# Tensor-engine loop for the query projection chunks between the unnormalised chunks and the start of attention

A Trainium2 kernel in raw Bass, reviewed for correctness before it was run.

## The reference

~~~python
import jax
import jax.numpy as jnp
from jax import lax
import numpy as np
D_MODEL = 1024
BATCH = 1
SEQ = 256
DEPTH = 2
DEC_BATCH = 8
DEC_SEQ = 8
PAST_LEN = 1024
PAGE_SIZE = 128
N_META = 16
N_HEADS = 16
N_KV_HEADS = 2
HEAD_DIM = D_MODEL // N_HEADS
GROUP = N_HEADS // N_KV_HEADS
ATT_W = N_HEADS * HEAD_DIM
KV_W = N_KV_HEADS * HEAD_DIM
WINDOW = 128
BLOCK = 128
ATT_SCALE = HEAD_DIM ** -0.5
REC_W = 5 * D_MODEL // 4
REC_BLOCKS = 16
REC_BW = REC_W // REC_BLOCKS
CONV_W = 4
LRU_C = 8.0
D_FF = 3 * D_MODEL
N_EXPERTS = 8
TOP_K = 2
EXPERT_FF = 3 * D_MODEL // 2
N_DENSE = (DEPTH + 1) // 2
N_MOE = DEPTH // 2
IN_SIZES = (ATT_W, KV_W, KV_W, REC_W, REC_W, D_MODEL, D_MODEL)
IN_W = sum(IN_SIZES)
RMS_EPS = 1e-6
kernel_name = 'hybrid_swa_sink_rglru_moe_step'
def rmsnorm(x, g):
    xf = x.astype(jnp.float32)
    y = xf * lax.rsqrt(jnp.mean(xf * xf, axis=-1, keepdims=True) + RMS_EPS)
    return (y * g.astype(jnp.float32)).astype(x.dtype)
def swiglu(h, w_gate, w_up, w_down):
    return (jax.nn.silu(h @ w_gate) * (h @ w_up)) @ w_down
def moe_ffn(h, w_router, b_router, w_gate, w_up, w_down):
    logits = (h @ w_router).astype(jnp.float32) + b_router.astype(jnp.float32)
    top_v, top_i = lax.top_k(logits, TOP_K)
    top_w = jax.nn.softmax(top_v, axis=-1)
    combine = jnp.sum(jax.nn.one_hot(top_i, N_EXPERTS, dtype=jnp.float32) * top_w[..., None], axis=-2)
    out = jnp.zeros_like(h)
    for e in range(N_EXPERTS):
        out = out + combine[..., e:e + 1].astype(h.dtype) * swiglu(h, w_gate[e], w_up[e], w_down[e])
    return out
def sink_softmax(s, mask, sinks):
    s = jnp.where(mask, s, -jnp.inf)
    sk = sinks[:, :, None, None]
    m = jnp.maximum(jnp.max(s, axis=-1, keepdims=True), sk)
    p = jnp.exp(s - m)
    return p / (jnp.sum(p, axis=-1, keepdims=True) + jnp.exp(sk - m))
def banded_window_attention(q, k, v, sinks):
    b, l = q.shape[0], q.shape[1]
    pad = (-l) % BLOCK
    lp = l + pad
    nb = lp // BLOCK
    def to_blocks(t, *tail):
        return jnp.pad(t, ((0, 0), (pad, 0), (0, 0), (0, 0))).reshape(b, nb, BLOCK, *tail)
    qb = to_blocks(q, N_KV_HEADS, GROUP, HEAD_DIM)
    kb = to_blocks(k, N_KV_HEADS, HEAD_DIM)
    vb = to_blocks(v, N_KV_HEADS, HEAD_DIM)
    def with_prev(t):
        prev = jnp.concatenate([jnp.zeros_like(t[:, :1]), t[:, :-1]], axis=1)
        return jnp.concatenate([prev, t], axis=2)
    kk = with_prev(kb)
    vv = with_prev(vb)
    qpos = jnp.arange(lp).reshape(nb, BLOCK) - pad
    kpos = qpos[:, :1] - BLOCK + jnp.arange(2 * BLOCK)[None, :]
    d = qpos[:, :, None] - kpos[:, None, :]
    mask = (kpos[:, None, :] >= 0) & (d >= 0) & (d <= WINDOW)
    s = jnp.einsum('bnqkgd,bnskd->bnkgqs', qb, kk, preferred_element_type=jnp.float32) * ATT_SCALE
    p = sink_softmax(s, mask[:, None, None], sinks.reshape(N_KV_HEADS, GROUP).astype(jnp.float32))
    o = jnp.einsum('bnkgqs,bnskd->bnqkgd', p.astype(vv.dtype), vv)
    o = o.reshape(b, lp, ATT_W)[:, pad:]
    return o, k[:, -WINDOW:], v[:, -WINDOW:]
def cached_window_attention(q, k, v, cache_k, cache_v, sinks):
    b, s_new = q.shape[0], q.shape[1]
    kk = jnp.concatenate([cache_k.astype(k.dtype), k], axis=1)
    vv = jnp.concatenate([cache_v.astype(v.dtype), v], axis=1)
    qpos = PAST_LEN + jnp.arange(s_new)
    kpos = PAST_LEN - WINDOW + jnp.arange(WINDOW + s_new)
    d = qpos[:, None] - kpos[None, :]
    mask = (d >= 0) & (d <= WINDOW)
    qg = q.reshape(b, s_new, N_KV_HEADS, GROUP, HEAD_DIM)
    s = jnp.einsum('bqkgd,bskd->bkgqs', qg, kk, preferred_element_type=jnp.float32) * ATT_SCALE
    p = sink_softmax(s, mask, sinks.reshape(N_KV_HEADS, GROUP).astype(jnp.float32))
    o = jnp.einsum('bkgqs,bskd->bqkgd', p.astype(vv.dtype), vv).reshape(b, s_new, ATT_W)
    return o, kk[:, -WINDOW:], vv[:, -WINDOW:]
def rglru_branch(xr, conv_prev, h_prev, pos, w_conv, b_conv, w_a, b_a, w_i, b_i, lam):
    b, l = xr.shape[0], xr.shape[1]
    xp = jnp.concatenate([conv_prev.astype(xr.dtype), xr], axis=1)
    xc = b_conv
    for j in range(CONV_W):
        xc = xc + xp[:, j:j + l] * w_conv[j]
    xb = xc.reshape(b, l, REC_BLOCKS, REC_BW)
    gate_a = jnp.einsum('blnc,ncd->blnd', xb, w_a).reshape(b, l, REC_W) + b_a
    gate_x = jnp.einsum('blnc,ncd->blnd', xb, w_i).reshape(b, l, REC_W) + b_i
    r = jax.nn.sigmoid(gate_a.astype(jnp.float32))
    i = jax.nn.sigmoid(gate_x.astype(jnp.float32))
    log_a = -LRU_C * r * jax.nn.softplus(-lam.astype(jnp.float32))
    a = jnp.exp(log_a)
    mult = jnp.where((pos == 0)[None, :, None], 1.0, jnp.sqrt(-jnp.expm1(2.0 * log_a)))
    bt = mult * i * xc.astype(jnp.float32)
    bt = bt.at[:, 0].add(a[:, 0] * h_prev.astype(jnp.float32))
    def combine(left, right):
        a_l, b_l = left
        a_r, b_r = right
        return a_l * a_r, a_r * b_l + b_r
    _, h = lax.associative_scan(combine, (a, bt), axis=1)
    h = h.astype(xr.dtype)
    return h, h[:, -1], xp[:, -(CONV_W - 1):]
def mixer_block(x, pos, attend, conv_prev, h_prev, p, l):
    b, n = x.shape[0], x.shape[1]
    hn = rmsnorm(x, p['ln_mix'][l])
    z = hn @ p['w_in'][l]
    offs = np.cumsum(IN_SIZES)[:-1].tolist()
    q, k, v, xr, yr, ga, gr = jnp.split(z, offs, axis=-1)
    q = q.reshape(b, n, N_HEADS, HEAD_DIM)
    k = k.reshape(b, n, N_KV_HEADS, HEAD_DIM)
    v = v.reshape(b, n, N_KV_HEADS, HEAD_DIM)
    att, k_state, v_state = attend(l, q, k, v, p['attn_sinks'][l])
    rec, h_last, conv_state = rglru_branch(
        xr, conv_prev, h_prev, pos, p['w_conv'][l], p['b_conv'][l], p['w_rg_a'][l], p['b_rg_a'][l],
        p['w_rg_i'][l], p['b_rg_i'][l], p['rg_lambda'][l])
    rec = rec * jax.nn.gelu(yr)
    merged = jax.nn.sigmoid(ga) * (att @ p['w_att_proj'][l]) + jax.nn.sigmoid(gr) * (rec @ p['w_rec_proj'][l])
    return x + merged @ p['w_out'][l], k_state, v_state, conv_state, h_last
def run_trunk(x, pos, attend, conv_prev, h_prev, p):
    ks, vs, cs, hs = [], [], [], []
    for l in range(DEPTH):
        x, k_s, v_s, c_s, h_s = mixer_block(x, pos, attend, conv_prev[l], h_prev[l], p, l)
        hf = rmsnorm(x, p['ln_ffn'][l])
        j = l // 2
        if l % 2 == 0:
            x = x + swiglu(hf, p['w_ffn_gate'][j], p['w_ffn_up'][j], p['w_ffn_down'][j])
        else:
            x = x + moe_ffn(hf, p['w_router'][j], p['b_router'][j], p['w_exp_gate'][j],
                            p['w_exp_up'][j], p['w_exp_down'][j])
        ks.append(k_s)
        vs.append(v_s)
        cs.append(c_s)
        hs.append(h_s)
    return rmsnorm(x, p['ln_final']), jnp.stack(ks), jnp.stack(vs), jnp.stack(cs), jnp.stack(hs)
def setup_inputs(seed: int = 0) -> dict:
    key = jax.random.key(seed)
    ks = jax.random.split(key, 40)
    f32 = jnp.float32
    def nrm(k, shape, scale):
        return jax.random.normal(k, shape, f32) * scale
    a0 = jax.random.uniform(ks[30], (DEPTH, REC_W), f32, minval=0.9, maxval=0.999)
    s0 = a0 ** (1.0 / LRU_C)
    return {
        'x_prompt': nrm(ks[0], (BATCH, SEQ, D_MODEL), 1.0),
        'x_sample': nrm(ks[1], (DEC_BATCH, DEC_SEQ, D_MODEL), 1.0),
        'cache_k': nrm(ks[2], (DEPTH, DEC_BATCH, WINDOW, N_KV_HEADS, HEAD_DIM), 1.0),
        'cache_v': nrm(ks[3], (DEPTH, DEC_BATCH, WINDOW, N_KV_HEADS, HEAD_DIM), 1.0),
        'state_conv': nrm(ks[4], (DEPTH, DEC_BATCH, CONV_W - 1, REC_W), 1.0),
        'state_rglru': nrm(ks[5], (DEPTH, DEC_BATCH, REC_W), 0.5),
        'meta_tokens': nrm(ks[6], (N_META, D_MODEL), 1.0),
        'ln_mix': 1.0 + nrm(ks[7], (DEPTH, D_MODEL), 0.02),
        'w_in': nrm(ks[8], (DEPTH, D_MODEL, IN_W), D_MODEL ** -0.5),
        'attn_sinks': nrm(ks[9], (DEPTH, N_HEADS), 0.5),
        'w_conv': nrm(ks[10], (DEPTH, CONV_W, REC_W), CONV_W ** -0.5),
        'b_conv': nrm(ks[11], (DEPTH, REC_W), 0.01),
        'w_rg_a': nrm(ks[12], (DEPTH, REC_BLOCKS, REC_BW, REC_BW), REC_BW ** -0.5),
        'b_rg_a': nrm(ks[13], (DEPTH, REC_W), 0.01),
        'w_rg_i': nrm(ks[14], (DEPTH, REC_BLOCKS, REC_BW, REC_BW), REC_BW ** -0.5),
        'b_rg_i': nrm(ks[15], (DEPTH, REC_W), 0.01),
        'rg_lambda': jnp.log(s0) - jnp.log1p(-s0),
        'w_att_proj': nrm(ks[16], (DEPTH, ATT_W, D_MODEL), ATT_W ** -0.5),
        'w_rec_proj': nrm(ks[17], (DEPTH, REC_W, D_MODEL), REC_W ** -0.5),
        'w_out': nrm(ks[18], (DEPTH, D_MODEL, D_MODEL), D_MODEL ** -0.5),
        'ln_ffn': 1.0 + nrm(ks[19], (DEPTH, D_MODEL), 0.02),
        'w_ffn_gate': nrm(ks[20], (N_DENSE, D_MODEL, D_FF), D_MODEL ** -0.5),
        'w_ffn_up': nrm(ks[21], (N_DENSE, D_MODEL, D_FF), D_MODEL ** -0.5),
        'w_ffn_down': nrm(ks[22], (N_DENSE, D_FF, D_MODEL), D_FF ** -0.5),
        'w_router': nrm(ks[23], (N_MOE, D_MODEL, N_EXPERTS), D_MODEL ** -0.5),
        'b_router': nrm(ks[24], (N_MOE, N_EXPERTS), 0.01),
        'w_exp_gate': nrm(ks[25], (N_MOE, N_EXPERTS, D_MODEL, EXPERT_FF), D_MODEL ** -0.5),
        'w_exp_up': nrm(ks[26], (N_MOE, N_EXPERTS, D_MODEL, EXPERT_FF), D_MODEL ** -0.5),
        'w_exp_down': nrm(ks[27], (N_MOE, N_EXPERTS, EXPERT_FF, D_MODEL), EXPERT_FF ** -0.5),
        'ln_final': 1.0 + nrm(ks[28], (D_MODEL,), 0.02),
    }
def reference(x_prompt, x_sample, cache_k, cache_v, state_conv, state_rglru, meta_tokens, ln_mix, w_in,
              attn_sinks, w_conv, b_conv, w_rg_a, b_rg_a, w_rg_i, b_rg_i, rg_lambda, w_att_proj, w_rec_proj,
              w_out, ln_ffn, w_ffn_gate, w_ffn_up, w_ffn_down, w_router, b_router, w_exp_gate, w_exp_up,
              w_exp_down, ln_final):
    p = dict(ln_mix=ln_mix, w_in=w_in, attn_sinks=attn_sinks, w_conv=w_conv, b_conv=b_conv, w_rg_a=w_rg_a,
             b_rg_a=b_rg_a, w_rg_i=w_rg_i, b_rg_i=b_rg_i, rg_lambda=rg_lambda, w_att_proj=w_att_proj,
             w_rec_proj=w_rec_proj, w_out=w_out, ln_ffn=ln_ffn, w_ffn_gate=w_ffn_gate, w_ffn_up=w_ffn_up,
             w_ffn_down=w_ffn_down, w_router=w_router, b_router=b_router, w_exp_gate=w_exp_gate,
             w_exp_up=w_exp_up, w_exp_down=w_exp_down, ln_final=ln_final)
    bp = x_prompt.shape[0]
    meta = jnp.broadcast_to(meta_tokens.astype(x_prompt.dtype)[None], (bp, N_META, D_MODEL))
    xp = jnp.concatenate([meta, x_prompt], axis=1)
    pos_p = jnp.arange(xp.shape[1])
    conv0 = jnp.zeros((DEPTH, bp, CONV_W - 1, REC_W), x_prompt.dtype)
    h0 = jnp.zeros((DEPTH, bp, REC_W), x_prompt.dtype)
    def attend_prompt(l, q, k, v, sinks):
        return banded_window_attention(q, k, v, sinks)
    y_p, new_k_prompt, new_v_prompt, new_conv_prompt, new_h_prompt = run_trunk(
        xp, pos_p, attend_prompt, conv0, h0, p)
    y_prompt = y_p[:, N_META:]
    pos_s = PAST_LEN + jnp.arange(x_sample.shape[1])
    def attend_sample(l, q, k, v, sinks):
        return cached_window_attention(q, k, v, cache_k[l], cache_v[l], sinks)
    y_sample, new_k_sample, new_v_sample, new_conv_sample, new_h_sample = run_trunk(
        x_sample, pos_s, attend_sample, state_conv, state_rglru, p)
    return (y_prompt, y_sample, new_k_prompt, new_v_prompt, new_conv_prompt, new_h_prompt,
            new_k_sample, new_v_sample, new_conv_sample, new_h_sample)
_drawn_inputs = setup_inputs
def setup_inputs(seed=0):
    import zlib
    import numpy as np
    out = dict(_drawn_inputs(seed))
    spreads = {}
    factors = {'attn_sinks': 4.426, 'b_rg_a': 6.026, 'b_rg_i': 8.0, 'ln_final': 2.727}
    for name, (base, spread) in spreads.items():
        noise = np.random.default_rng([zlib.crc32(name.encode()), seed]).standard_normal(out[name].shape)
        drawn = base * np.exp(spread * noise) if base else spread * noise
        out[name] = jnp.asarray(drawn.astype(out[name].dtype))
    for name, factor in factors.items():
        out[name] = (out[name] * factor).astype(out[name].dtype)
    return out
~~~

## The kernel before

This version failed with a data race:

~~~text
RaceCondition: Single-core race (core 0)
READ(wlo0_54) without proper synchronization with prior op WRITE(raw0_50) that updates raw_loaded0 to 80, but this READ only waited on raw_loaded0 >= 64. The prior op is SDMA packets on HWDGE queue of SP (qSPDynamicHW) engines 0,1,2,3,4,5,6,7,8,9,10,11,12,13,14,15 (#24 on engine 0).
Prior Instruction I-275 :  SP DMACopy out=[dt.float32@raw0_50_set:[[1024, 128], [1, 1024]], R64[SP_bcreg0_lo:SP_bcreg0_hi]] in=[dt.float32@w_mix_set:R[SP_tmp_273][[1024, 128], [1, 1024]], R64[SP_bcreg0_lo:SP_bcreg0_hi]] queue=qSPDynamicHW mode=Copy oob_is_err=True cce_op=AluOpType.bypass single_packet=False ant_dge_precooked=True  update:S[raw_loaded0]+=16
Current Instruction I-8181 :  PE Matmult out=[dt.float32@ps0_set:[[512, 128], [1, 336]]] in=[dt.float32r@xnh_62_set:[[2688, 128], [1, 336]], dt.float32r@wlo0_54_set:[[1024, 128], [1, 128]]] start_tensor_calc=False stop_tensor_calc=False tile_size=(128, 128) tile_position=(0, 0) 
~~~

Parts that the change does not touch are left out, as marked.

~~~python
from contextlib import ExitStack
import numpy as np
import concourse.bass as bass
from concourse import mybir
F32 = mybir.dt.float32
F32R = mybir.dt.float32r
I32 = mybir.dt.int32
U32 = mybir.dt.uint32
ALU = mybir.AluOpType
ACT = mybir.ActivationFunctionType
AX = mybir.AxisListType.X
P = 128
D = 1024
KD = D // P
META, SEQ, SB, SS = 16, 256, 8, 8
TP = META + SEQ
TS = SB * SS
T = TP + TS
WIN = 128
HD = 64
REC = 1280
KR = REC // P
CW = 4
EP = CW - 1 + SS
EXT = CW - 1 + TP + SB * EP
C = EXT - (CW - 1)
FF = 3072
KF = FF // P
EFF = 1536
NE = 8
SLOTS = 128
EPS = 1e-6
BASE_ADDR = 16512
NT, TR = 3, T // 3
CH = 8 * P
N_IN = 46
N_G, N_A, N_R, N_O = 8, 8, 10, 8
N_Q, N_MG = 20, 16
C_I, N_I = N_Q - 2, N_MG + 2
N_U = 12
C_G = N_Q + N_MG
C_Y = C_G + N_G
C_A = C_Y + KR
C_R = C_A + N_A
C_O = C_R + N_R
K1 = 6
SCANS = {0: (4, 5), 2: (6, 7), 3: (8, 9)}
REC_STEPS = {2: (0, 1, 2), 3: (3, 4), 4: (5, 6), 5: (7, 8), 6: (9,)}
N_MIX = N_IN + N_G + N_A + N_R + N_O
N_FFN = 3 * KF
N_EXP = 36
N_MOE = NE * N_EXP
BASE = [0, N_MIX + N_FFN]
RING = 4
N_BANKS = 6
MRING, MSPLIT, LEAD = 24, 8, 7
N_OWN, N_EARLY = 2, 18
N_NEXT = 4
NR = 6
N_WARM = (12, 18)
SC_BANK = [0, 1, 4, 5, 6, 7, 2, 3]
TOK_BANK = [2, 3, 4, 5, 6, 2]
DUMP = T
ATT_UNITS = [("A", 0), ("A", 1), ("A", 2), ("B", 0), ("B", 1), ("A", 3)] + [("B", u) for u in range(2, 8)] +\
    [("C", 0)] + [("D", u) for u in range(4)]
NU = len(ATT_UNITS)
ATT_W = {"A": 128, "B": 256, "C": 144, "D": 136}
ATT_N = {"A": 4, "B": 2, "C": 2, "D": 2}
CONV_AT = (3, 6, 9, 11, 13, 15, 17, 18)
SINK0 = {"A": 0, "B": 16, "C": 32, "D": 34}
CONST_SIZES = [("ident", 128), ("ones", 128), ("mA", 256), ("mB", 256), ("mC", 144), ("mD", 136),
               ("tri", 128), ("iota", 128), ("rank", 24), ("valid", 24)]
PAR_SIZES = [("ln_mix", 8), ("ln_ffn", 8), ("w_conv", 40), ("b_conv", 10), ("b_a", 10), ("b_i", 10),
# ... lines 74 to 80 left out
CONST, N_CONST = offsets(CONST_SIZES)
PAR, N_PAR = offsets(PAR_SIZES)
GATE_IN = [[0, 1], [0, 1, 2], [1, 2, 3], [2, 3, 4], [3, 4]]
STATE_IN = KR * (SB * 3 + SB)
STATE_OUT = KR * (3 + SB * 3 + 1 + SB)
def build_step(nc, w_mix, w_ffn, w_moe, x_in, consts_in, par_in, misc_in, state_in, kc_in, vc_in,
               o_y, o_kp, o_vp, o_ks, o_vs, o_state):
    with ExitStack() as ctx:
        slab = ctx.enter_context(nc.sbuf_tensor("slab", [P, 212800 // 4], F32))
# ... lines 90 to 99 left out
        whi = [at(f"whi{i}", [P, 8, P], F32R, 27136 + 4096 * i) for i in range(RING)]
        xnh = at("xnh", [P, KD, T], F32R, 43520)
        xnl = at("xnl", [P, KD, T], F32R, 54272)
        atth = at("atth", [P, KD, T], F32R, 156736)
        attl = at("attl", [P, KD, T], F32R, 65024)
# ... lines 105 to 107 left out
        R_, E_, XC_, I_ = 127808, 142208, 156736, 171136
# ... lines 109 to 160 left out
        tok_d = nc.dram_tensor("tok_d", [T + SLOTS, D], F32)
        ysum_d = nc.dram_tensor("ysum_d", [T + SLOTS, D], F32)
# ... lines 163 to 200 left out
        ps = [ctx.enter_context(nc.psum_tensor(f"ps{i}", [P, 512], F32)) for i in range(8)]
        def sem(name):
            return ctx.enter_context(nc.semaphore(name))
# ... lines 204 to 211 left out
        nt_done, xhi_done, xlo_done = sem("nt_done"), sem("xhi_done"), sem("xlo_done")
        x_added, z_evac = sem("x_added"), sem("z_evac")
        ext_history, ext_ready, conv_saved, xc_split = sem("ext_history"), sem("ext_ready"), sem("conv_saved"), sem("xc_split")
        gate_evac = sem("gate_evac")
# ... lines 216 to 278 left out
        def _(sy):
# ... lines 280 to 285 left out
            def stream(src, c0, n):
                first = 0
                if c0 == 0:
# ... lines 289 to 292 left out
                    sy.dma_start(misc[:, :], misc_in).then_inc(masks_loaded, 16)
                with sy.Fori(first // 4, n // 4) as i:
                    for j in range(4):
                        sy.wait_ge(pe_chunk, i * 4 + (c0 + j + 1 - RING))
# ... lines 297 to 314 left out
            n_turns = sy.value_load(nit[0:1, 1:2], min_val=N_MOE // MRING - 1, max_val=3 * N_MOE // MRING - 1)
            with sy.Fori(0, n_turns) as i:
                for j in range(MRING):
                    sy.wait_ge(mpe_chunk, i * MRING + (j + 1))
# ... lines 319 to 327 left out
        def _(pool):
# ... lines 329 to 336 left out
            for l in range(2):
                z0 = N_IN * l
                if l == 0:
                    pool.wait_ge(x_loaded[3], 16)
# ... lines 341 to 353 left out
                pool.tensor_copy(seqs(ext)[:, :, :, 0:3], stin[:, 0:240].rearrange("p (k b j) -> p k b j", k=KR, b=SB))\
                    .then_inc(ext_history, 1)
                pool.wait_ge(pe_chunk, BASE[l] + N_U)
                if l == 0:
                    pool.memset(vp[:, 2, :], 0.0).then_inc(v_zero, 1)
                pool.memset(vnew[:, :, :], 0.0).then_inc(v_zero, 1)
                pool.wait_ge(z_evac, z0 + 1)
                pool.wait_ge(kcache_loaded, 16 * (l + 1))
                pool.tensor_copy(kc[:, :, WIN:WIN + SS], qkx[:, 8, TP:T].rearrange("p (b s) -> p b s", b=SB))\
# ... lines 363 to 370 left out
                pool.wait_ge(k_ready, l + 1)
                pool.wait_ge(z_evac, z0 + 2)
                pool.dma_start(o_kp[l], qkx[:, 8, TP - WIN:TP]).then_inc(kv_out_done, 16)
                pool.dma_start(o_vp[l], qkx[:, 9, TP - WIN:TP]).then_inc(kv_out_done, 16)
# ... lines 375 to 426 left out
            n_rounds = pool.value_load(nit[0:1, 0:1], min_val=1, max_val=3)
            with pool.Fori(0, n_rounds) as r:
                for e in range(NE):
                    gather(e + 1, r)
# ... lines 431 to 458 left out
        def _(act):
# ... lines 460 to 499 left out
            for l in range(2):
                c0, u0 = BASE[l], NU * l
                root(2 * l)
                def project(m0, n, tile0):
                    with act.Fori(0, n // 4) as i:
                        for j in range(4):
                            c = c0 + m0 + j
                            hi(c + 2, i, 4)
                            act.wait_ge(pe_chunk, i * 4 + (c + 1))
                            copy(qkx[:, bass.ds(i * 4 + (tile0 + j), 1), :], ps[c % 2][:, 0:T]).then_inc(z_evac, 1)
                def exps(u):
                    kind, _ = ATT_UNITS[u]
# ... lines 512 to 527 left out
                def out(u):
                    act.wait_ge(pv_mm, u0 + u + 1)
                    dst, src = att_part(u)
                    copy(dst, src).then_inc(o_evac, 1)
                for j in range(N_U):
                    if l:
                        hi(c0 + j + 2)
# ... lines 535 to 538 left out
                    if 1 <= j <= KD:
                        act.wait_ge(nt_done, KD * l + j)
                        copy(xnh[:, j - 1, :], nt[:, j - 1, :]).then_inc(xhi_done, 1)
                    if l == 0 and j == KD + 1:
                        act.wait_ge(c_ready, 1)
                        nc.scalar.activation(sp_e[:, :], sp_e[:, :], ACT.Exp, scale=-1.0).then_inc(sp_exp, 1)
                act.wait_ge(z_evac, N_IN * l + N_U)
                project(N_U, 4, 0)
                act.wait_ge(vt_mm, l + 1)
                act.wait_ge(v_zero, l + 2)
# ... lines 549 to 552 left out
                for t in (4, 5):
# ... lines 554 to 557 left out
                    act.wait_ge(pe_chunk, c + 1)
                    copy(qkx[:, t, :], ps[c % 2][:, 0:T]).then_inc(z_evac, 1)
                for s in range(NU + 2):
                    c = c0 + C_I + s - 1
                    if 1 <= s <= N_I:
                        hi(c + 2)
# ... lines 564 to 567 left out
                    if 1 <= s <= N_I:
                        act.wait_ge(pe_chunk, c + 1)
                        if s >= 3:
                            copy(gates[:, s - 3, kept(l)], ps[c % 2][:, kept(l)]).then_inc(z_evac, 1)
                        else:
                            copy(qkx[:, 5 + s, :], ps[c % 2][:, 0:T]).then_inc(z_evac, 1)
                    if s + 1 < NU:
                        exps(s + 1)
                act.wait_ge(z_evac, N_IN * l + N_Q + N_MG)
                for j in range(N_G):
                    c = c0 + C_G + j
# ... lines 579 to 612 left out
                for j in range(N_A):
# ... lines 614 to 618 left out
                    if j in (1, 2):
                        if j == 1:
                            act.wait_ge(z_evac, N_IN * (l + 1))
                        half = slice(5 * (j - 1), 5 * j)
                        nc.scalar.activation(yr[:, half, kept(l)], yr[:, half, kept(l)], ACT.Gelu_apprx_tanh).then_inc(yr_ready, 1)
# ... lines 624 to 627 left out
                if l == 0:
# ... lines 629 to 640 left out
                    for j in range(4):
# ... lines 642 to 645 left out
                        if j % 2 == 0:
                            gate_silu(j // 2)
                    with act.Fori(0, KF // 2 - 1) as i:
                        for j in range(4):
                            hi(f0 + 4 + j + 2, i, 4)
# ... lines 651 to 696 left out
            def expert(e, r):
# ... lines 698 to 727 left out
                for h in range(2):
# ... lines 729 to 733 left out
                    nc.scalar.activation(dst[:, 512 * h:512 * h + 512], ps[2 + h][:, :], ACT.Copy,
                                         scale=scales[:, 2 * e:2 * e + 1]).then_inc(ye_hi if last else ye_done, 1)
            with act.Fori(0, n_rounds) as r:
                for e in range(NE):
                    expert(e, r)
# ... lines 739 to 743 left out
        def _(ve):
# ... lines 745 to 773 left out
            def normal_low(l, k):
                ve.wait_ge(xhi_done, KD * l + k + 1)
                v.tensor_tensor(xnl[:, k, :], nt[:, k, :], f32(xnh[:, k, :]), ALU.subtract).then_inc(xlo_done, 1)
            def softplus(part):
                a, b = PAR["lam"]
# ... lines 779 to 826 left out
            for l in range(2):
                c0, u0 = BASE[l], NU * l
                for j in range(N_U):
                    if l:
                        lo(c0 + j + 2)
# ... lines 832 to 836 left out
                    ve.wait_ge(pe_chunk, c0 + j + 1)
                    v.tensor_tensor(qkx[:, 8 + j, :], ps[j % N_BANKS][:, 0:T], rstd[:, :], ALU.mult).then_inc(z_evac, 1)
                    if j < KD:
                        normal(2 * l, j)
# ... lines 841 to 844 left out
                def lines():
                    ve.wait_ge(z_evac, N_IN * l + 12)
                    v.tensor_copy(ext[:, :, 3:3 + TP], qkx[:, 10:20, 0:TP]).then_inc(ext_ready, 1)
                    v.tensor_copy(seqs(ext)[:, :, :, 3:EP],
# ... lines 849 to 897 left out
                lines()
                for j in range(13, C_I):
                    lo(c0 + j + 2)
                    if j == C_I - 3:
                        if l == 0:
                            ve.wait_ge(masks_loaded, 32)
                        maxima(0)
                    if j == C_I - 2:
                        weights(0)
                    if j == 14:
                        conv(0)
                for s in range(N_I + 1):
                    if s + 1 < NU:
                        maxima(s + 1)
                    if s >= 1:
                        lo(c0 + C_I + s + 1)
                    if s in CONV_AT:
                        conv(CONV_AT.index(s) + 1)
                    if s == 5:
                        ve.wait_ge(z_evac, N_IN * l + N_Q)
                        v.tensor_copy(qt[:, 0:128].rearrange("p (h s) -> p h s", h=KD), qkx[:, 0:8, 256:TP])
                        v.tensor_copy(qt[:, 128:].rearrange("p (b h s) -> p h b s", b=SB, h=KD),
# ... lines 920 to 944 left out
                for t in range(KR):
                    lo(c0 + C_Y + t + 2)
                    ve.wait_ge(pe_chunk, c0 + C_Y + t + 1)
                    v.tensor_copy(yr[:, t, kept(l)], ps[t % 4][:, kept(l)]).then_inc(z_evac, 1)
                    if t in (2, 4, 6, 9):
                        squares((2, 4, 6, 9).index(t))
# ... lines 951 to 1006 left out
                if l == 0:
# ... lines 1008 to 1028 left out
                    for j in range(4):
# ... lines 1030 to 1036 left out
                        else:
                            gate_scaled(j // 2)
                    with ve.Fori(0, KF // 2 - 1) as i:
                        for j in range(4):
                            lo(f0 + 4 + j + 2, i, 4)
# ... lines 1042 to 1080 left out
                                          ALU.add, ALU.is_equal)
                ins.then_inc(sel_built, 1)
            def row_numbers():
                return v.tensor_tensor(rr[rows, :].rearrange("p (t e n) -> p t e n", t=NT, n=NR)[:, :, :, 0],
                                     tokoff[rows, :].unsqueeze(2).to_broadcast([TR, NT, NE]), e3(pm), ALU.subtract)
            def both_scales(e):
                return v.tensor_reduce(scales[:, 2 * e:2 * e + 2], ps[7][:, 1:5].rearrange("p (s n) -> p s n", n=2), AX, ALU.add)
            def slot_rows(e, r, bank=7):
                ve.wait_ge(idx_mm, r * NE + (e + 1))
                e = e % NE
                if e:
                    both_scales(e)
                v.tensor_tensor(idx[:, e:e + 1], ps[bank][:, 0:1], dump[:, :], ALU.add).then_inc(idx_ready, 1)
            ve.wait_ge(pos_mm, 1)
            step(v.scalar_tensor_tensor(out=pm[rows, :], in0=ps[4][rows, 0:24], scalar=1.0, in1=f32(msk[rows, :]), op0=ALU.add, op1=ALU.mult))
            step(row_numbers())
            select(0)
            ve.wait_ge(pos_mm, 2)
            step(v.tensor_reduce(cnt[rows, :], ps[0][rows, 0:8], AX, ALU.max))
            slot_rows(0, 0)
            step(v.tensor_scalar(c_a[rows, :], cnt[rows, :], float(SLOTS), None, ALU.is_gt))
            step(v.tensor_scalar(cnt[rows, :], cnt[rows, :], float(2 * SLOTS), None, ALU.is_gt))
            step(v.tensor_tensor(cnt[rows, :], cnt[rows, :], c_a[rows, :], ALU.add))
            v.tensor_scalar(nit[rows, 0:1], cnt[rows, :], 1.0, None, ALU.add)
            v.tensor_scalar(nit[rows, 1:2], cnt[rows, :], float(N_MOE // MRING), float(N_MOE // MRING - 1), ALU.mult, ALU.add)
            v.tensor_scalar(nit[rows, 2:3], cnt[rows, :], float(2 * KD), float(KD + 1), ALU.mult, ALU.add).then_inc(rounds_ready, 1)
            ve.wait_ge(top_exp, 1)
            step(v.tensor_scalar(w1[rows, :], e2[rows, :], 1.0, None, ALU.add))
            step(v.reciprocal(w1[rows, :], w1[rows, :]))
            step(v.tensor_tensor(w2[rows, :], e2[rows, :], w1[rows, :], ALU.mult))
            step(v.tensor_tensor(e3(oh1), e3(oh1), per_row(w1), ALU.mult))
            step(v.tensor_tensor(e3(oh2), e3(oh2), per_row(w2), ALU.mult))
            step(v.tensor_tensor(cwt[rows, :], oh1[rows, :], oh2[rows, :], ALU.add))
            cols = rr[rows, :].rearrange("p (s n) -> p s n", n=NR)
            cols4 = rr[rows, :].rearrange("p (t e n) -> p t e n", t=NT, n=NR)
            v.tensor_copy(cols[:, :, 1], cwt[rows, :])
            step(v.tensor_copy(cols4[:, :, :, 3], per_row(rt3)))
            v.tensor_tensor(cols[:, :, 2], cwt[rows, :], f32(cols[:, :, 1]), ALU.subtract)
            v.tensor_tensor(cols4[:, :, :, 4], per_row(rt3), f32(cols4[:, :, :, 3]), ALU.subtract).then_inc(cw_ready, 1)
            v.memset(c_a[:, :], 0.0).then_inc(round_added, 1)
            ve.wait_ge(rounds_ready, 1)
            n_rounds = ve.value_load(nit[0:1, 0:1], min_val=1, max_val=3)
            def low_rows(e, f, r):
                ve.wait_ge(xe_hi, r * (2 * NE) + (2 * e + f + 1))
                v.tensor_tensor(xel[e % 2][:, 4 * f:4 * f + 4, :], ps[5 + f][:, :].rearrange("p (k n) -> p k n", k=4),
                                f32(xeh[e % 2][:, 4 * f:4 * f + 4, :]), ALU.subtract).then_inc(xe_lo, 1)
            def expert(e, r):
                if e == 0:
                    mlo(N_NEXT, r)
                    low_rows(0, 0, r)
                    low_rows(0, 1, r)
                    for q in range(N_NEXT + 1, LEAD):
                        mlo(q, r)
                last = e == NE - 1
                for j in range(N_EXP):
                    if not (last and j >= N_EXP - LEAD + N_NEXT):
                        mlo(e * N_EXP + j + LEAD, r)
                    if e == 0 and j == 2:
                        ve.wait_ge(cw_mm, r + 1)
                        both_scales(0).then_inc(cw_ready, 1)
                    if e < NE - 1 and j == 4:
                        if e == 0:
                            ve.wait_ge(cw_mm, r + 1)
                        else:
                            ve.wait_ge(idx_mm, r * NE + (e + 1))
                        select(e + 1)
                    if e < NE - 1 and j == 6:
                        slot_rows(e + 1, r)
                    if j in (7, 15, 27):
                        n = 3 * e + (7, 15, 27).index(j)
                        ve.wait_ge(mpe_chunk, r * N_MOE + (e * N_EXP + j + 1))
                        ve.wait_ge(m_silu, r * (3 * NE) + (n + 1))
                        if n:
                            ve.wait_ge(t_mm, r * (3 * NE) + n)
                        v.scalar_tensor_tensor(out=eh[:, :], in0=ps[1][:, :], scalar=scales[:, 2 * e + 1:2 * e + 2], in1=esg[:, :],
                                               op0=ALU.mult, op1=ALU.mult).then_inc(m_h, 1)
                    if j in (12, 24, 30):
                        n = 3 * e + (12, 24, 30).index(j)
                        ve.wait_ge(ht_hi, r * (3 * NE) + (n + 1))
                        v.tensor_tensor(htl[n % 2][:, :, :], ps[4][:, :].rearrange("p (k n) -> p k n", k=4),
                                        f32(hth[n % 2][:, :, :]), ALU.subtract).then_inc(ht_lo, 1)
                    if e < NE - 1 and j in (20, 28):
                        low_rows(e + 1, j // 28, r)
                    if last and 24 <= j <= 31:
                        m = j - 24
                        ve.wait_ge(ysum_mm, r * KD + (m + 1))
                        v.tensor_tensor(x[:, m, :], ps[5 + m % 3][:, 0:T], x[:, m, :], ALU.add).then_inc(m_add, 1)
                    if last and j == 22:
                        ve.wait_ge(st_mm, r + 1)
                        v.tensor_scalar(pm[rows, :], pm[rows, :], float(SLOTS), None, ALU.subtract).then_inc(pm_next, 1)
                        ve.wait_ge(pm_next, r * 2 + 1)
                        row_numbers().then_inc(pm_next, 1)
                        ve.wait_ge(pm_next, r * 2 + 2)
                        select(0)
                if last:
                    ve.wait_ge(ye_hi, r * 2 + 1)
                    v.scalar_tensor_tensor(out=yel[:, :], in0=ps[2][:, :], scalar=scales[:, 2 * e:2 * e + 1],
                                           in1=f32(yeh[:, 0:512]), op0=ALU.mult, op1=ALU.subtract).then_inc(ye_lo, 1)
                    slot_rows(NE, r)
                    for m in range(KD):
                        ve.wait_ge(sc_mm, r * KD + (m + 1))
                        v.tensor_tensor(x[:, m, :], ps[SC_BANK[m]][:, 0:T], x[:, m, :], ALU.add).then_inc(m_add, 1)
                    ve.wait_ge(m_add, r * (2 * KD) + 2 * KD)
                    v.memset(c_a[:, :], 0.0).then_inc(round_added, 1)
            with ve.Fori(0, n_rounds) as r:
                for e in range(NE):
                    expert(e, r)
            reciprocal(4)
            for k in range(KD):
                normal(4, k)
        @block.tensor
        def _(pe):
            mm = nc.tensor.matmul
            def three(out, wh, wl, xh, xl, start, stop):
                mm(out, wh, xh, start=start, stop=False)
                mm(out, wh, xl, start=False, stop=False)
                return mm(out, wl, xh, start=False, stop=stop)
            def sum_squares(n):
                pe.wait_ge(acc_done, (KD - 1) * (n + 1))
                mm(ps[7][:, 0:T], ones, acc[:, :], start=True, stop=True).then_inc(sumsq_done, 1)
            def chunk(c, out, xh, xl, i=0, step_=0, start=True, stop=True, ready=None, count=0, sums=None):
                pe.wait_ge(lo_done, i * step_ + (c + 1))
                for k in range(8):
                    if ready is not None:
                        pe.wait_ge(ready, count + k + 1)
                    if k == 7 and sums is not None:
                        sum_squares(sums)
                    ins = three(out, whi[c % RING][:, k, :], wlo[c % RING][:, k, :], xh[:, k, :], xl[:, k, :],
                                start and k == 0, stop and k == 7)
                ins.then_inc(pe_chunk, 1)
            for l in range(2):
                c0, u0 = BASE[l], NU * l
                for j in range(N_U):
                    if j >= N_BANKS:
                        pe.wait_ge(z_evac, N_IN * l + j - N_BANKS + 1)
                    if l == 0 and j == 3:
                        pe.wait_ge(consts_loaded, 16)
                    chunk(c0 + j, ps[j % N_BANKS][:, 0:T], xuh, xul, ready=None if j else xu_lo, count=16 * l,
                          sums=2 * l if j == (0 if l else 3) else None)
                pe.wait_ge(xlo_done, KD * (l + 1))
                with pe.Fori(0, (C_I - 2 - N_U) // 2) as i:
                    for j in range(2):
                        pe.wait_ge(z_evac, i * 2 + (N_IN * l + N_U - 2 + j + 1))
                        chunk(c0 + N_U + j, ps[j % 2][:, 0:T], xnh, xnl, i, 2)
                pe.wait_ge(z_evac, N_IN * l + 2)
                vt = qkx[:, 9, :]
                for t in range(3):
                    a, b = 128 * t, min(128 * t + 128, TP)
                    nc.tensor.transpose(ps[6][0:b - a, 128 * t:128 * t + 128], vt[:, a:b], ident)
                for b in range(SB):
                    ins = nc.tensor.transpose(ps[(5, 7)[b // 4]][0:SS, 128 * (b % 4):128 * (b % 4) + 128],
                                              vt[:, TP + SS * b:TP + SS * b + SS], ident)
                ins.then_inc(vt_mm, 1)
                def scores(u):
                    kind, k = ATT_UNITS[u]
                    if u >= 2:
                        pe.wait_ge(s_neg, u0 + u - 1)
                    if u == 1:
                        pe.wait_ge(v_ready, 4 * (l + 1))
                    if kind == "A":
                        pe.wait_ge(z_evac, N_IN * l + 12 + 2 * k + 2)
                    elif kind == "B":
                        pe.wait_ge(z_evac, N_IN * l + 12 + k + 1)
                    elif kind == "C":
                        pe.wait_ge(qt_ready, l + 1)
                    elif kind == "D":
                        pe.wait_ge(k_ready, l + 1)
                    for i in range(2):
                        for g in range(2):
                            r = slice(64 * g, 64 * g + 64)
                            bank = ps[2 + 2 * (u % 2) + g]
                            if kind == "A":
                                ins = mm(bank[:, 128 * i:128 * i + 128], qkx[r, 2 * k + i, 0:128], qkx[r, 8, 0:128], start=True, stop=True)
                            elif kind == "D":
                                b = 2 * k + i
                                w = ATT_W["D"]
                                ins = mm(bank[r, w * i:w * i + w], qt[r, 128 + 64 * b:192 + 64 * b], kc[r, b, :], start=True, stop=True)
                            elif i == 0 and kind == "B":
                                ins = mm(bank[:, 0:256], qkx[r, k, 128:256], qkx[r, 8, 0:256], start=True, stop=True)
                            elif i == 0:
                                ins = mm(bank[:, 0:144], qt[r, 0:128], qkx[r, 8, 128:TP], start=True, stop=True)
                    ins.then_inc(s_mm, 1)
                scores(0)
                for c in (C_I - 2, C_I - 1):
                    pe.wait_ge(z_evac, N_IN * l + c - 1)
                    chunk(c0 + c, ps[c % 2][:, 0:T], xnh, xnl)
                def turn(u):
                    kind, _ = ATT_UNITS[u]
                    q, w = u % 2, ATT_W[kind]
                    pe.wait_ge(p_norm, u0 + u + 1)
                    if u >= 1:
                        pe.wait_ge(pt_copied, 2 * (u0 + u))
                    for s in range(4):
                        if kind in "AB":
                            out, src = ps[6][:, 128 * s:128 * s + 128], sp[q][:, 128 * s:128 * s + 128]
                        else:
                            n = P if s < 2 else w - P
                            a = w * (s % 2) + (0 if s < 2 else P)
                            out, src = ps[6][0:n, 128 * s:128 * s + 128], sp[q][:, a:a + n]
                        ins = nc.tensor.transpose(out, src, ident)
                    ins.then_inc(pt_mm, 1)
                def values(u):
                    kind, k = ATT_UNITS[u]
                    q = u % 2
                    pe.wait_ge(pt_copied, 2 * (u0 + u + 1))
                    if u >= 1:
                        pe.wait_ge(o_evac, u0 + u)
                    for g in range(2):
                        r = slice(64 * g, 64 * g + 64)
                        if kind == "A":
                            for i in range(2):
                                ins = mm(ps[7][r, 128 * i:128 * i + 128], vp[:, 0, r], pt[q][:, 2 * g + i, :], start=True, stop=True)
                        elif kind == "B":
                            for t in range(2):
                                ins = mm(ps[7][r, 0:128], vp[:, t, r], pt[q][:, 2 * g + t, :], start=t == 0, stop=t == 1)
                        elif kind == "C":
                            mm(ps[7][r, 0:128], vp[:, 1, r], pt[q][:, g, :], start=True, stop=False)
                            ins = mm(ps[7][r, 0:128], vp[:, 2, r], pt[q][:, 2 + g, :], start=False, stop=True)
                        else:
                            for i in range(2):
                                b = 2 * k + i
                                out = ps[7][r, 64 * i:64 * i + 64]
                                mm(out, vc[:, b, r], pt[q][:, i, r], start=True, stop=False)
                                ins = mm(out, vnew[:, b, r], pt[q][:, 2 + i, r], start=False, stop=True)
                    ins.then_inc(pv_mm, 1)
                for s in range(NU + 1):
                    if s + 1 < NU:
                        scores(s + 1)
                    if s < N_I:
                        pe.wait_ge(z_evac, N_IN * l + C_I + s - 1)
                        tokens = kept(l) if s >= 2 else slice(0, T)
                        chunk(c0 + C_I + s, ps[s % 2][:, tokens], xnh[:, :, tokens], xnl[:, :, tokens])
                    if s < NU:
                        turn(s)
                    if s == 1:
                        pe.wait_ge(vcache_loaded, 16 * (l + 1))
                    if s >= 1:
                        values(s - 1)
                for j in range(N_G):
                    c = c0 + C_G + j
                    half, part, pair = j // 4, j % 2, j // 2
                    pe.wait_ge(lo_done, c + 1)
                    slot = 0
                    for i in ((3, 4) if part else (0, 1, 2)):
                        pe.wait_ge(xc_split, KR * l + 5 * half + GATE_IN[i][-1] + 1)
                        if pair:
                            pe.wait_ge(gate_evac, 20 * l + 5 * (pair - 1) + i + 1)
                        for k in GATE_IN[i]:
                            t = 5 * half + k
                            ins = three(ps[2 + i][:, 0:C], whi[c % RING][:, slot, :], wlo[c % RING][:, slot, :], xch[:, t, :],
                                        xcl[:, t, :], k == GATE_IN[i][0], k == GATE_IN[i][-1])
                            slot += 1
                    ins.then_inc(pe_chunk, 1)
                for m in range(KR):
                    if m == 2:
                        pe.wait_ge(gate_evac, 20 * (l + 1))
                    pe.wait_ge(z_evac, N_IN * l + N_Q + N_MG + (m - 1 if m < 2 else max(m - 3, 0)))
                    chunk(c0 + C_Y + m, ps[m % 4][:, kept(l)], xnh[:, :, kept(l)], xnl[:, :, kept(l)])
                for m in range(N_A):
                    if m < 2:
                        pe.wait_ge(z_evac, N_IN * (l + 1) + m - 1)
                    elif m >= 4:
                        pe.wait_ge(ap_post, KD * l + m - 3)
                    chunk(c0 + C_A + m, ps[m % 4][:, kept(l)], atth[:, :, kept(l)], attl[:, :, kept(l)], ready=None if m else att_lo, count=KD * l)
                for n in range(KD * KR):
                    m, k, c = n // KR, n % KR, c0 + C_R + n // 8
                    if n % 8 == 0:
                        pe.wait_ge(lo_done, c + 1)
                    if k == 0 and m >= 2:
                        pe.wait_ge(rp_post, KD * l + m - 1)
                    if m == 0:
                        pe.wait_ge(rec_split, KR * l + k + 1)
                    ins = three(ps[4 + m % 2][:, kept(l)], whi[c % RING][:, n % 8, :], wlo[c % RING][:, n % 8, :], rech[:, k, kept(l)],
                                recl[:, k, kept(l)], k == 0, k == KR - 1)
                    if n % 8 == 7:
                        ins.then_inc(pe_chunk, 1)
                def feature(k):
                    pe.wait_ge(x_added, 16 + k + 1)
                    mm(ps[7][0:9, 0:T], wr9[:, 9 * k:9 * k + 9], x[:, k, :], start=k == 0, stop=False)
                    if k == 4:
                        pe.wait_ge(tok_a, 1)
                    pe.wait_ge(xg_done, k + 1)
                    for t in range(NT):
                        ins = nc.tensor.transpose(ps[TOK_BANK[NT * (k // 4) + t]][0:TR, P * (k % 4):P * (k % 4) + P],
                                                  xg[k % 2][:, TR * t:TR * t + TR], ident)
                    ins.then_inc(tok_mm, 1)
                for m in range(N_O):
                    if m >= 2:
                        pe.wait_ge(x_added, 16 * l + m - 1)
                    if l == 1 and m == 0:
                        pe.wait_ge(router_set, 4)
                        mm(ps[6][:, 0:1], const("tri"), ones[:, 0:1], start=True, stop=True).then_inc(iota_mm, 1)
                    chunk(c0 + C_O + m, ps[m % 2][:, kept(l)], mgh[:, :, kept(l)], mgl[:, :, kept(l)], ready=None if m else mg_split, count=KD * l)
                    if l == 1 and m == 1:
                        pe.wait_ge(iota_read, 2)
                    if l == 1 and m:
                        feature(m - 1)
                if l == 0:
                    f0 = N_MIX
                    def gate_up(m, i=0):
                        q = m % 2
                        if m >= 2:
                            pe.wait_ge(ffn_g, i * 2 + (m - 1))
                        chunk(f0 + 2 * m, ps[2 * q][:, 0:T], xuh, xul, i, 4, ready=None if m else xu_lo, count=KD, sums=None if m else 1)
                        if m >= 2:
                            pe.wait_ge(ffn_u, i * 2 + (m - 1))
                        chunk(f0 + 2 * m + 1, ps[2 * q + 1][:, 0:T], xuh, xul, i, 4)
                    gate_up(0)
                    gate_up(1)
                    with pe.Fori(0, KF // 2 - 1) as i:
                        gate_up(2, i)
                        gate_up(3, i)
                    with pe.Fori(0, 2) as i:
                        for j in range(12):
                            m, third = j // 3, j % 3
                            if m == 0:
                                pe.wait_ge(ffn_lo, 8 * (third + 1))
                            if third == 0:
                                pe.wait_ge(x_added, i * 4 + (KD + m - 1))
                            chunk(f0 + 2 * KF + j, ps[4 + m % 2][:, 0:T], hfh[:, 8 * third:8 * third + 8, :],
                                  hfl[:, 8 * third:8 * third + 8, :], i, 12, third == 0, third == 2)
            pe.wait_ge(acc_done, (KD - 1) * 3 + KD - 2)
# ... lines 1403 to 1569 left out
            pe.wait_ge(tok_b, NT)
            with pe.Fori(0, n_rounds) as r:
                for e in range(NE):
                    expert(e, r)
# ... lines 1574 to 1577 left out
def kernel(**inputs):
    import concourse.bacc as bacc
    from concourse.bass_utils import run_bass_kernel_spmd
    f = {k: np.asarray(v) for k, v in inputs.items()}
# ... lines 1582 to 1633 left out
    consts = np.concatenate([
        np.eye(P), np.ones((P, P)), np.tile(m_a, (1, 2)), mask(p, 256), mask(p % 16, 144), mask(p % 8, 136),
        (p < np.arange(P)[None, :]) * 1.0, np.broadcast_to(np.arange(SLOTS), (P, SLOTS)),
        np.broadcast_to(np.tile(NE - np.arange(NE), 3), (P, 24)),
# ... lines 1638 to 1649 left out
    misc = np.concatenate([cols(f["ln_final"]), f["w_router"][0].reshape(KD, P, NE).transpose(1, 0, 2).reshape(P, -1),
                           np.broadcast_to(np.tile(f["b_router"][0], 3), (P, 24))], axis=1)
# ... lines 1652 to 1662 left out
    args = [nc.dram_tensor(k, a.shape, F32, kind="ExternalInput").ap() for k, a in arrays.items()]
    args += [nc.dram_tensor(k, s, F32, kind="ExternalOutput").ap() for k, s in outs.items()]
# ... lines 1665 to 1678 left out
~~~

## The change

The projection streams its weights in chunks through a four-slot ring of high and low halves. Query chunks 12 to 15 of each layer are to be multiplied with the normalised activations, alternating PSUM banks 0 and 1. The change writes these four chunks out as a Python loop in place of a two-trip hardware loop. Each chunk then takes its own ring slot, and the PSUM evacuation waits keep the same values.

~~~diff
--- before.py
+++ after.py
@@ -1217,12 +1217,11 @@
                         pe.wait_ge(consts_loaded, 16)
                     chunk(c0 + j, ps[j % N_BANKS][:, 0:T], xuh, xul, ready=None if j else xu_lo, count=16 * l,
                           sums=2 * l if j == (0 if l else 3) else None)
                 pe.wait_ge(xlo_done, KD * (l + 1))
-                with pe.Fori(0, (C_I - 2 - N_U) // 2) as i:
-                    for j in range(2):
-                        pe.wait_ge(z_evac, i * 2 + (N_IN * l + N_U - 2 + j + 1))
-                        chunk(c0 + N_U + j, ps[j % 2][:, 0:T], xnh, xnl, i, 2)
+                for j in range(N_U, C_I - 2):
+                    pe.wait_ge(z_evac, N_IN * l + j - 1)
+                    chunk(c0 + j, ps[j % 2][:, 0:T], xnh, xnl)
                 pe.wait_ge(z_evac, N_IN * l + 2)
                 vt = qkx[:, 9, :]
                 for t in range(3):
                     a, b = 128 * t, min(128 * t + 128, TP)
~~~

## The check

The check is the build for the chip, then a run in the instruction-level simulator with its race detector on. The run must end, and the outputs must be finite and agree with the reference within bounds. The ways it can end:

A. it passes
B. a data race: two accesses to the same memory (SBUF, PSUM or DRAM) that nothing orders, a PSUM bank conflict among them
C. a semaphore race: a wait that different increments can meet, or an increment or clear that is not ordered with a wait and can change what the wait sees
D. deadlock or hang: instructions wait on each other for ever, whether the build finds the cycle, the simulator stops, or the run times out
E. NaN or inf turns up in an output or on the way
F. wrong values: finite, but they differ from the reference by more than the check allows
G. a read of memory that was never written or still holds another tile's data, or an access out of bounds
H. the build refuses the kernel: no space, an operand or instruction that the hardware rules do not allow, or a check of the builder such as low-precision accumulation
I. the chip stops the program with an error

## The review, before the run

**What the old loop did.** `C_I = 18` and `N_U = 12`, so the old `Fori` ran two trips of two bodies for chunks 12 to 15. `chunk` picks its slot with `whi[c % RING]`, where `c` is a Python number and `RING = 4`. The bodies had c = 12 and 13, so both trips read slots 0 and 1, although chunks 14 and 15 lie in slots 2 and 3.

The report agrees. Load 5 of slot 0 (`raw_loaded0` = 80) is chunk 16. It is released by `sy.wait_ge(pe_chunk, i * 4 + (c0 + j + 1 - RING))`, that is by 13, which chunk 12 supplies. Trip 1 then read `wlo0` while that load was in flight. The data would also have been wrong.

**Ring slots now.** `chunk(c0 + j, ...)` with j = 12..15 gives slots 0, 1, 2, 3, because `BASE` is 0 and 152, both multiples of four. The wait is `lo_done >= c0 + j + 1`, one value per chunk. The load of chunk c + 4 waits for `pe_chunk >= c + 1`, so each slot is reused only after its reader ends.

**Other hardware loops with static slots.** In `gate_up` the bodies cover four chunks a trip. The down projection covers 12 a trip. `project` has four bodies and one trip. The loader steps by four. All are multiples of `RING`, so the same fault does not recur in the visible loops over this ring.

**PSUM banks 0 and 1.** The wait `N_IN * l + j - 1` equals the old expression for all four chunks.
- Chunk 12 waits for 11; bank 0 last held tile 6.
- Chunk 13 waits for 12; bank 1 last held tile 7.
- Chunks 14 and 15 wait for 13 and 14, the evacuations of chunks 12 and 13.

**Who raises `z_evac`.** VectorE raises it 12 times. ScalarE waits for `N_IN * l + N_U`, then raises it 4 + 2 + 18 times, and VectorE adds 10. The sum is 46 = `N_IN`. The two engines' runs do not mix within the visible code.

**Deadlock.** ScalarE issues `hi(c + 2)` before waiting for chunk c, so hi(14) precedes its wait for chunk 12. Chunk 14 needs lo(14) and the evacuation of chunk 12, and neither needs chunk 14. Load 16 needs only chunk 12. `maxima(0)` at j = 15 comes after lo(17), and scores(0) needs `z_evac >= 14`. lo(18) precedes `weights(0)`. No cycle is visible. The call of lo(14) itself is in lines left out.

**Following code.** The V transposes write banks 5, 6 and 7. Bank 5 last held tile 11, and chunk 13's wait for 12 covers it. scores(0) uses banks 2 and 3 (tiles 8 and 9, evacuated). scores(1) uses banks 4 and 5 after `v_ready >= 4 * (l + 1)`; the same wait precedes turn(0) on bank 6 and values(0) on bank 7.

**Attention order.** ("A", 3) is unit 5 and needs `z_evac >= 20`. ScalarE reaches 20 at s = 2, while TensorE asks at s = 4. `qt` is built at s = 5 after the same count.

**Activations.** `xlo_done >= KD * (l + 1)` stands before chunk 12, so all eight tiles of `xnh` and `xnl` exist. Accumulation starts at k == 0 and stops at k == 7 in one bank. By the PSUM page of the Trainium skill, the start clears that bank's written bits, and no other open group shares it.

**Build.** The unrolling adds two chunks of 24 matmuls per layer, with the same operands and shapes. Chunk indices and `z_evac` waits are now constants.

**Least trusted.** The earlier run stopped in layer 0 at the second trip, so this run says nothing of attention, FFN or MoE in this version. Much of that code, including the bodies of `maxima`, `weights` and `conv` and the aliased slab addresses, is left out. A second fault there, most likely another race on an aliased buffer, cannot be excluded.

Chances: A 0.68, B 0.12, C 0.03, D 0.05, E 0.02, F 0.06, G 0.02, H 0.01, I 0.01.

Forecast: A.

## The result

The version failed with a data race.

~~~text
PsumBankConflict: PSUM bank conflict (core 0): PE WRITE(ps0) and the earlier DVE READ(ps0) both use PSUM bank 0, partitions 0-31, and nothing orders them: the earlier instruction is DVE instruction #468 and engine PE is only synchronized with DVE instructions through #467. Two engines may not access one 2048-byte PSUM bank within the same 32-partition quadrant at the same time, reads included and whether or not their bytes overlap (here partitions 0-127 on DVE and 0-127 on PE): the bank is one single-ported RAM per partition and the hardware does not arbitrate. On trn2 the NEFF runs to completion and NRT reports TRAINIUM_NC_ERROR_TYPE_PSUM_COLLISION (NRT_EXEC_COMPLETED_WITH_ERR, code 1004), a colliding read can return corrupted data and a colliding Activation or DVE write is mostly dropped; measured for every pairing of a PE write, an Activation read or write and a DVE read or write in one block, clean across quadrants and across banks. Order the two with a semaphore wait, or put them on different banks. (neuron-cc's scheduler fences such pairs, in a pass concourse does not run; Tile serializes the accesses to each PSUM bank.)
Prior Instruction I-5154 : DVE TensorTensor wait:S[pe_chunk]>=79 out=[dt.float32@x_49_set+2016:[[2688, 128], [1, 336]]] in=[dt.float32@ps0_set:[[512, 128], [1, 336]], dt.float32@x_49_set+2016:[[2688, 128], [1, 336]]] op=AluOpType.add  update:S[x_added]++1
Current Instruction I-10260 :  PE Matmult wait:S[xu_lo]>=9 out=[dt.float32@ps0_set:[[512, 128], [1, 336]]] in=[dt.float32r@xuh_92_set:[[2688, 128], [1, 336]], dt.float32r@whi0_58_set:[[1024, 128], [1, 128]]] start_tensor_calc=True stop_tensor_calc=False tile_size=(128, 128) tile_position=(0, 0) 
~~~

## The repair

A later version passed the same check. Against the failing version:

~~~diff
--- before.py
+++ after.py
@@ -1378,18 +1378,19 @@
                     f0 = N_MIX
                     def gate_up(m, i=0):
                         q = m % 2
                         if m >= 2:
                             pe.wait_ge(ffn_g, i * 2 + (m - 1))
                         chunk(f0 + 2 * m, ps[2 * q][:, 0:T], xuh, xul, i, 4, ready=None if m else xu_lo, count=KD, sums=None if m else 1)
                         if m >= 2:
                             pe.wait_ge(ffn_u, i * 2 + (m - 1))
                         chunk(f0 + 2 * m + 1, ps[2 * q + 1][:, 0:T], xuh, xul, i, 4)
+                    pe.wait_ge(x_added, KD - 1)
                     gate_up(0)
                     gate_up(1)
                     with pe.Fori(0, KF // 2 - 1) as i:
                         gate_up(2, i)
                         gate_up(3, i)
                     with pe.Fori(0, 2) as i:
                         for j in range(12):
                             m, third = j // 3, j % 3
                             if m == 0:
~~~

## Why

**Where it stopped.** The refused matmul waits for `xu_lo` >= 9, reads `whi0` and tile 0 of `xuh`, and writes `ps0` with `start_tensor_calc=True`. That fits the first matmul of `gate_up(0)` in layer 0. Its call is `chunk(f0 + 2 * m, ps[2 * q][:, 0:T], ..., ready=None if m else xu_lo, count=KD, ...)`. With m = 0 the bank is 0. Chunk f0 = 80 uses slot 0, and the first `ready` wait is KD + 0 + 1 = 9.

**The other party.** The earlier DVE instruction adds `ps0` into `x` at offset 2016 after `pe_chunk` >= 79, and raises `x_added`.
- C_O = 20 + 16 + 8 + 10 + 8 + 10 = 72, so output-projection chunk m = 6 is chunk 78, and its completion makes `pe_chunk` 79.
- 2016 = 6 × 336, so this is tile 6 of `x`.
- `chunk(c0 + C_O + m, ps[m % 2]...)` puts m = 6 in bank 0.

So the add is the evacuation of output tile 6, and it makes `x_added` 7.

**What PE had waited for.** Inside the output loop, `pe.wait_ge(x_added, 16 * l + m - 1)` covers a bank's previous use two tiles back. Its last value in layer 0, at m = 7, is 6, which is the add of tile 5. Before `gate_up(0)` nothing then waits on `x_added` for the adds of tiles 6 and 7.

`gate_up` guards its banks only under `if m >= 2:`, so m = 0 enters bank 0 with two waits. One is `lo_done` >= 81. The other is `xu_lo` >= 9, which needs one feature tile of the new round. Neither covers the add of tile 6. Later `ready` waits in the same chunk reach 16, but the k = 0 matmuls have already written the bank.

The tool says PE knew DVE through #467, and the add is #468. One reading fits: if the output loop on DVE calls `lo(c + 2)` before each evacuation, as the printed `yr` loop does, then `lo(80)` raises `lo_done` to 81 directly before the add. That loop is not printed, so the identity of #467 is not settled.

**The repair.** The single line `pe.wait_ge(x_added, KD - 1)` before `gate_up(0)` waits for 7, which is exactly the add of tile 6. It cures the hazard, because the read must now complete before PE writes the bank. Chunk 78, which that add waits for, precedes the new wait on PE, and the passing run did not deadlock. The later version differs only in this line and passed.

KD - 1 is enough because bank 1, last read by the add of tile 7, is next written by chunk 81. Before that chunk, PE has passed `xu_lo` >= 16. If feature tile 7 is built from `x` tile 7, as the naming and counts indicate, that implies the add. The producer of `xu_lo` is not printed, but the passing run agrees.

**What is unrelated.** The unrolling of chunks 12 to 15 did not create this conflict. The `gate_up` and output-loop lines are the same before and after the change. The old run stopped earlier, at the stale ring slot, and did not reach this point. Whether the two accesses overlapped in time is not shown; the tool reports only that nothing orders them.

## On a chip

It can do harm. The Trainium skill's page "PSUM — Partial Sum Buffer" states that a TensorE write and a VectorE read of one bank and quadrant at the same time raise a collision error (status 1004), and that the colliding read can return wrong data. Without overlap, a late add would still read what the gate matmuls had written there instead of output tile 6; how often either would happen is not shown.

## The review in hindsight

The review closed the old fault correctly, and its counts for chunks 12 to 15 hold. It went wrong in scope.

Under "PSUM banks 0 and 1" it checked only "for all four chunks", and its bank checks under "Following code" end at the start of attention. For the FFN it wrote "In `gate_up` the bodies cover four chunks a trip", which tests the weight ring but not the banks. It then held a second fault to be "most likely another race on an aliased buffer" and gave B 0.12. That left unchecked, past the start of attention, the assumption that every new phase waits for the previous phase's last evacuations.

The printed TensorE code shows the gap. The last output-loop wait on `x_added` is `16 * l + m - 1` with l = 0 and m = 7, that is 6, for eight evacuations. The next writer of `ps[0]` is `gate_up(0)`, whose bank guards both stand under `if m >= 2:`. Its other waits are `lo_done`, `xu_lo` from 9 upward and, at k = 7, `acc_done`. Listing the last user and the first next user of bank 0 at that boundary would have pointed to the pair before any run, although the producer of `xu_lo` is not printed.

The review did rightly note that the earlier run stopped in layer 0, so code after that point had not been tested by it.

## What to carry to other kernels

When a fix lets a run get further, review the code beyond the old stopping point as untested. At each boundary between phases, list each PSUM bank's last user and its next user on another engine. A loop that waits "two tiles back" leaves its last two evacuations uncovered by its own waits, and a following loop guarded by `if m >= 2` may take over those banks unguarded. A wait on an input tile does not by itself protect a bank: check that the awaited count cannot be reached before the bank's last read has completed.
